# A change to a kernel

A Trainium2 kernel in raw Bass. Each change is traced through the code before it is run; then its result is given, and at the end why.

## The inputs

From the reference program:

~~~python
D_MODEL = 1024
BATCH = 1
SEQ = 256
DEPTH = 2
N_MIXERS = 2
N_CONV_LAYERS = (DEPTH + 1) // 2
N_MLA_LAYERS = DEPTH // 2
N_DENSE_LAYERS = (DEPTH + 1) // 2
N_MOE_LAYERS = DEPTH // 2
CONV_WIDTH = 3
N_HEADS = 8
QK_NOPE_DIM = 128
QK_ROPE_DIM = 64
QK_HEAD_DIM = QK_NOPE_DIM + QK_ROPE_DIM
V_HEAD_DIM = 128
Q_LORA_RANK = 384
KV_LORA_RANK = 256
ROPE_THETA = 10000.0
Q_BLOCK = 128
D_FF_DENSE = 2816
N_EXPERTS = 8
TOP_K = 2
D_FF_EXPERT = 2048
EPS = 1e-6
DEPTH_2 = 1
CHUNK = 64
MEM_LEN = 256
FOX_HEADS = 8
FOX_HEAD_DIM = 64
FOX_WIDTH = FOX_HEADS * FOX_HEAD_DIM
POOL_WIDTH = D_MODEL - FOX_WIDTH
POOL_WINDOWS = (2, 4, 8, 16)
POOL_GROUPS = len(POOL_WINDOWS)
POOL_GROUP_DIM = POOL_WIDTH // POOL_GROUPS
IN_COLS = 3 * FOX_WIDTH + POOL_WIDTH + FOX_HEADS
MEM_HEADS = 4
MEM_HEAD_DIM = 128
MEM_WIDTH = MEM_HEADS * MEM_HEAD_DIM
D_FF = ((-(-8 * D_MODEL // 3) + 255) // 256) * 256
_drawn_inputs = setup_inputs
def setup_inputs(seed=0):
    out = dict(first_inputs(seed))
    for name, value in second_inputs(seed + 1).items():
        if name != "x":
            out[name + "_2"] = value
    return out
def setup_inputs(seed=0):
    import zlib
    import numpy as np
    out = dict(_drawn_inputs(seed))
    spreads = {}
    factors = {'mla_q_a_norm': 8.0,
     'mla_kv_a_norm': 6.504,
     'mla_q_norm': 8.0,
     'mla_k_norm': 7.701,
     'g_q_fox_2': 6.218,
     'g_k_fox_2': 8.0,
     'g_mem_q_2': 8.0,
     'g_mem_kv_2': 8.0,
     'g_q_mem_2': 8.0,
     'g_k_mem_2': 8.0,
     'g_ffn_2': 8.0}
    for name, (base, spread) in spreads.items():
        noise = np.random.default_rng([zlib.crc32(name.encode()), seed]).standard_normal(out[name].shape)
        drawn = base * np.exp(spread * noise) if base else spread * noise
        out[name] = __import__('jax').numpy.asarray(drawn.astype(out[name].dtype))
    for name, factor in factors.items():
        out[name] = (out[name] * factor).astype(out[name].dtype)
    return out
~~~

## The kernel

This version passes the check below. Parts that the changes do not touch are left out, as marked.

~~~python
from contextlib import ExitStack
import concourse.bass as bass
import numpy as np
from concourse import mybir
P = 128
F32 = mybir.dt.float32
F32R = mybir.dt.float32r
I32 = mybir.dt.int32
ALU = mybir.AluOpType
ACT = mybir.ActivationFunctionType
AX = mybir.AxisListType
D = 1024
KD = D // P
T = 2
S = T * P
# ... lines 16 to 26 left out
QK = NOPE + ROPE
# ... lines 28 to 30 left out
E = 8
# ... lines 32 to 52 left out
C_IDENT, C_MASK, C_BEFORE, C_UPTO, C_ONES, C_IOTA, C_FREQ, C_TIE, C_ASIDE, C_SEL = np.cumsum(
    [0, P, 3 * P, P, P, P, P, ROPE // 2, E, 2 * T]).tolist()
C_END = C_SEL + FOX_HEADS * P
# ... lines 56 to 84 left out
GAIN_AT = {name: sum(n for _, n in GAINS[:i]) for i, (name, _) in enumerate(GAINS)}
N_GAINS = sum(n for _, n in GAINS)
def weight_stream(A):
# ... lines 88 to 99 left out
    first = []
# ... lines 101 to 137 left out
def build(nc, A, out, upto=None):
    slots_in = nc.dram_tensor("moe_slots_in", (SLOT_ROWS + 2 * S, D), F32, kind="Internal").ap()
    slots_out = nc.dram_tensor("moe_slots_out", (E, P, D), F32, kind="Internal").ap()
    first, last = weight_stream(A)
# ... lines 142 to 148 left out
    with ExitStack() as ctx:
        sems = {}
        def sem(name):
            if name not in sems:
                sems[name] = ctx.enter_context(nc.semaphore(name))
            return sems[name]
# ... lines 155 to 165 left out
        const = sb("const", [P, C_END])
# ... lines 167 to 171 left out
        rinv = sb("rinv", [P, T])
# ... lines 173 to 180 left out
        pos_i = sb("pos_i", [P, T], I32)
# ... lines 182 to 185 left out
        overflow = sb("overflow", [1, 1], I32)
        ident = const[:, C_IDENT:C_IDENT + P]
        mask = const[:, C_MASK:C_MASK + 3 * P]
        earlier = const[:, C_BEFORE:C_BEFORE + P]
        upto_now = const[:, C_UPTO:C_UPTO + P]
        ones = const[:, C_ONES:C_ONES + P]
        iota = const[:, C_IOTA:C_IOTA + P]
        M = {}
# ... lines 194 to 214 left out
               qk_ss=[P, T, 2 * HEADS], qk_root=[P, T, 2 * HEADS], qk_rinv=[P, T, 2 * HEADS])
        region(moe_g=[P, D], h=[P, T, D],
               gT_hi=([P, KD, P], F32R), gT_lo=([P, KD, P], F32R), e_act=[P, QUARTERS, HALF],
# ... lines 218 to 224 stand in the diff
        region(mem=[P, T, D])
        region(mkv=[P, T, 2 * MEM], **memory,
               z=[P, T, 3 * FOX + HALF], fqT=[P, FOX_HEADS, S], fkT=[P, FOX_HEADS // 2, S],
# ... lines 228 to 238 left out
        bank = [ctx.enter_context(nc.psum_tensor(f"bank{i}", [P, HALF], F32)) for i in range(8)]
# ... lines 240 to 247 left out
        W1, W2 = Stream("w1", first), Stream("w2", last)
# ... lines 249 to 258 left out
        def load_expert(c, e, first, view, k, n):
            slot = c % EXPERT_RING
            if first and c < RING:
                nc.sync.wait_ge(W1.low, MOE0 + c - RING + 1)
            elif first and c < EXPERT_RING:
# ... lines 264 to 272 left out
        def split_high(i, e, stream):
# ... lines 274 to 282 left out
            nc.scalar.activation(w_hi[:, slot, :n], raw_of(i, stream)[:, :n], ACT.Copy).then_inc(stream.high, 1)
        def split_low(i, e, stream):
            slot, n = i % RING, stream.size(i)
            nc.vector.wait_ge(stream.high, i + 1 + EXPERT_CHUNKS * e)
            nc.vector.tensor_tensor(w_lo[:, slot, :n], raw_of(i, stream)[:, :n], w_hi[:, slot, :n].bitcast(F32),
                                    ALU.subtract).then_inc(stream.low, 1)
# ... lines 289 to 299 left out
        def before(part, signal):
            times, by = gives[signal]
            names = list(by)
            return times * sum(by[n] for n in names[:names.index(part)])
# ... lines 304 to 331 left out
        def _(sp):
# ... lines 333 to 337 left out
            for i, (_, view, k, n) in enumerate(first[:min(ENDS1, MOE0)]):
                load(i, W1, view, k, n)
                if i == 1:
                    sp.dma_start(const[:, P:], A["shape_const"][:, P:]).then_inc(sem("loaded_const"), 16)
            if "moe" in parts:
                def store_rows(e):
                    sp.wait_ge(sem("moe_y"), 1 + e)
# ... lines 345 to 377 left out
            for half in range(2):
                sp.wait_ge(sem("x_updated"), before(parts[-1], "x_updated") + 2 * half + 2)
# ... lines 380 to 384 left out
        def _(pool):
# ... lines 386 to 418 left out
            small(forget_w[:, :, :], A["w_in_2"][0][:, 3 * FOX + HALF:].rearrange("(k p) h -> p k h", p=P), "forget")
            small(forget_b[:, :], A["b_forget_2"][0:1, :].partition_broadcast(P), "forget")
            if "moe" in parts:
# ... lines 422 to 429 stand in the diff
                for choice in range(2):
                    for t in range(T):
                        pool.indirect_dma_start(
                            slots_in[:, :], bass.IndirectOffsetOnAxis(ap=M["row_to"][:, choice, t:t + 1], axis=0),
                            M["h"][:, t, :], None).then_inc(sem("moe_dispatched"), 16)
                pool.wait_ge(sem("moe_rows_stored"), 16 * E)
                for choice in range(2):
                    for t in range(T):
                        pool.indirect_dma_start(
                            returned(choice, t), None, slots_out.rearrange("e p d -> (e p) d"),
                            bass.IndirectOffsetOnAxis(ap=M["row_from"][:, choice, t:t + 1], axis=0))\
                            .then_inc(sem("moe_returned"), 16)
            if "fox" in parts:
                pool.wait_ge(sem("x_updated"), before("moe", "x_updated") + 4)
# ... lines 444 to 455 left out
        def _(act):
# ... lines 457 to 468 left out
            def norm(p, src, ready, gname, hi, ss, rt, between=None):
                table(ACT.Sqrt)
                for b in range(4):
                    act.wait_ge(sem("xT_turned"), before(p, "xT_turned") + b + 1)
                    for j in range(2):
                        k = 2 * b + j
                        ins = A_(hi[:, k, :], bank[4 + b][:, j * S:(j + 1) * S], ACT.Copy, scale=g(gname, k))
                    ins.then_inc(sem("xT_high"), 1)
                if between:
                    between()
                act.wait_ge(sem(ready[1][0]), ready[1][1])
                mean_square(p, src, ss, rt)
            def mean_square(p, src, ss, rt):
# ... lines 482 to 485 left out
                A_(rt[:, :], ss[:, :], ACT.Sqrt, bias=eps[:, :], scale=1.0 / D).then_inc(sem("root"), 1)
            def ffn(p, w):
                first_chunk, hi = start_of[p + "_up"], M[p + "_hi"]
                norm(p, x, x_ready[p], GAIN_OF[p], xT_hi, sumsq, root)
                act.wait_ge(sem("rinv"), before(p, "rinv") + 1)
                turned = 0
                def act_high(group):
                    nonlocal turned
                    for j in range(FF_GROUPS[group][1] // S):
                        act.wait_ge(sem("act_turned"), before(p, "act_turned") + turned + 1)
                        b = 4 + 2 * (group % 2) + j
                        A_(hi[:, 2 * turned:2 * turned + 2, :].rearrange("p k s -> p (k s)"), bank[b][:, :],
                           ACT.Copy).then_inc(sem("act_high"), 1)
# ... lines 499 to 514 left out
            def attention(p, n_heads, blocks, scale, turn, value_part, filler=None):
                st, s_, p_, pT = M[p + "_st"], M[p + "_s"], M[p + "_p"], M[p + "_pT"]
                width = blocks[-1][1]
                def exps(h):
# ... lines 519 to 521 left out
                    for t, (a, b) in enumerate(blocks):
                        ins = A_(p_[:, h % 2, a:b], s_[:, a:b], ACT.Exp, bias=st[:, h % 2, 1, t:t + 1],
                                 scale=scale, accum_out=st[:, h % 2, 2, t:t + 1])
                    ins.then_inc(sem("exps_done"), 1)
                def copy_turned(h):
# ... lines 527 to 529 left out
                    A_(pT[:, h % 2, :], bank[7][:, :width], ACT.Copy).then_inc(sem("pT"), 1)
                def value_high(h):
                    act.wait_ge(sem("values_in_psum"), before(p, "values_in_psum") + h + 1)
                    dst, src = value_part(h, xT_hi)
                    A_(dst, src, ACT.Copy).then_inc(sem("value_high"), 1)
# ... lines 535 to 543 left out
            A_(gain[:, :KD], bank[0][:, :KD], ACT.Copy).then_inc(sem("gains_ready"), 1)
# ... lines 545 to 548 left out
            A_(gain[:, KD:], bank[7][:, KD:N_GAINS], ACT.Copy).then_inc(sem("gains_ready"), 1)
# ... lines 550 to 554 left out
            A_(nsin[:, :, :], sin[:, :, :], ACT.Copy, scale=-1.0).then_inc(sem("rope_tables"), 1)
            act.wait_ge(sem("gains_ready"), 2)
            act.wait_ge(sem("rinv"), before("conv", "rinv") + 1)
# ... lines 558 to 562 left out
            def conv_v_turned(half):
                for j in range(2):
                    act.wait_ge(sem("conv_v_turned"), 2 * half + j + 1)
                    k = 4 * half + 2 * j
                    A_(M["vT"][:, k:k + 2, 2:], bank[4 + j][:, :].rearrange("p (k s) -> p k s", k=2),
                       ACT.Copy).then_inc(sem("conv_vT"), 1)
# ... lines 569 to 586 left out
            if "mla" in parts:
                dn, q, kv, tmp = M["dn"], M["q"], M["kv"], M["tmp"]
                norm("mla", x, x_ready["mla"], GAIN_OF["mla"], xT_hi, sumsq, root)
                act.wait_ge(sem("rinv"), before("mla", "rinv") + 1)
# ... lines 591 to 597 left out
                for j in range(2):
                    used(w1, i + 2 * j + 1)
                    for t in range(T):
                        ins = A_(dn[:, t, j * n:(j + 1) * n], bank[2 * j + t][:, :n], ACT.Copy,
                                 scale=rinv[:, t:t + 1])
# ... lines 603 to 615 left out
                for t in range(T):
                    ins = A_(junk[:, t, Q_RANK + KV_RANK:DOWN_COLS], dn[:, t, Q_RANK + KV_RANK:], ACT.Square,
                             accum_out=M["rope_ss"][:, t:t + 1])
                ins.then_inc(sem("mla_rope_squares"), 1)
                act.wait_ge(sem("mla_rope_squares"), 1)
                for pair in range(HEADS // 2):
                    w1.ahead(start_of["mla_ukv"] + pair // 2)
                    act.wait_ge(sem("mla_kv_done"), pair + 1)
                    for h in (2 * pair, 2 * pair + 1):
                        for t in range(T):
                            ins = A_(junk[:, t, h * NOPE:(h + 1) * NOPE], kv[:, t, h * 2 * P:h * 2 * P + NOPE],
                                     ACT.Square, accum_out=M["qk_ss"][:, t, HEADS + h:HEADS + h + 1])
# ... lines 628 to 630 left out
                for t in range(T):
                    ins = A_(M["qk_root"][:, t, HEADS:], M["qk_ss"][:, t, HEADS:], ACT.Sqrt, bias=M["k_bias"][:, t:t + 1],
                             scale=1.0 / QK)
                ins.then_inc(sem("mla_qk_root"), 1)
                w1.ahead(start_of["mla_uq"])
                in_junk = D // QK
                for pair in range(UQ_GROUPS):
                    act.wait_ge(W1.used, start_of["mla_uq"] + pair + 1)
                    for t in range(T):
                        ins = A_(q[:, t, pair * 2 * QK:(pair + 1) * 2 * QK], bank[2 * (pair % 2) + t][:, :2 * QK], ACT.Copy,
                                 scale=M["c_rinv"][:, t:t + 1])
                    ins.then_inc(sem("mla_q_done"), 1)
                    act.wait_ge(sem("mla_q_done"), pair + 1)
                    for h in (2 * pair, 2 * pair + 1):
                        for t in range(T):
                            at_ = HALF + ((h - in_junk) * T + t) * QK
                            dst = junk[:, t, h * QK:(h + 1) * QK] if h < in_junk else tmp[:, at_:at_ + QK]
                            ins = A_(dst, q[:, t, h * QK:(h + 1) * QK], ACT.Square,
                                     accum_out=M["qk_ss"][:, t, h:h + 1])
                    ins.then_inc(sem("mla_q_squares"), 1)
                act.wait_ge(sem("mla_q_squares"), UQ_GROUPS)
                A_(M["qk_root"][:, :, :HEADS], M["qk_ss"][:, :, :HEADS], ACT.Sqrt, bias=eps[:, :], scale=1.0 / QK)\
                    .then_inc(sem("mla_qk_root"), 1)
                def turn(h):
                    act.wait_ge(sem("mla_nope_turned"), h + 1)
                    if h >= 2:
                        act.wait_ge(sem("scores_in_psum"), before("mla", "scores_in_psum") + h - 1)
                    A_(M["qkT"][:, h % 2, :S], bank[4][:, :S], ACT.Copy, scale=g("q_nope"))
                    A_(M["qkT"][:, h % 2, S:], bank[4][:, S:], ACT.Copy, scale=g("k_nope")).then_inc(sem("mla_qkT"), 1)
                def split_out(h):
                    w1.ahead(start_of["mla_out"] + h // 2 - AHEAD)
                attention("mla", HEADS, [(0, P), (P, 3 * P)], QK ** -0.5, turn,
                          lambda h, o: (o[:, h, :], bank[VALUE_BANKS[h % 2]][:, :S]), split_out)
                w1.ahead(start_of["mla_out"] + 3)
            if "moe" in parts:
                h_, rt, rc = M["h"], M["rt"], M["rc"]
# ... lines 667 to 676 stand in the diff
                    A_(dst.rearrange("p k s -> p (k s)"), bank[b][:, :], ACT.Copy).then_inc(sem("moe_job_high"), 1)
                def rows_high(number, b, half):
                    job_high(number, b, M["gT_hi"][:, 4 * half:4 * half + 4, :])
                def turn_high(number, quarter):
# ... lines 681 to 685 left out
                def expert(e):
# ... lines 687 to 704 left out
                    for half in range(2):
                        ins = A_(M["y"][:, half * HALF:(half + 1) * HALF], bank[half][:, :], ACT.Copy)
                    ins.then_inc(sem("moe_y"), 1)
                def expert_put(e, n, number, job, last):
                    for c in range(EXPERT_CHUNKS):
# ... lines 710 to 716 left out
                        if c == 22:
                            act.wait_ge(W1.used, MOE0 + c + EXPERT_CHUNKS * e)
                            if last:
                                act.wait_ge(sem("moe_rows_stored"), 16 * E)
                            else:
                                act.wait_ge(sem("moe_put"), 4 * n)
# ... lines 723 to 729 stand in the diff
                    expert(e)
                expert_put(E - 1, 0, FIRST_PUT, 1, True)
                act.wait_ge(sem("overflow_known"), 1)
# ... lines 733 to 741 left out
            if "fox" in parts:
# ... lines 743 to 745 left out
                norm("fox", x, x_ready["fox"], GAIN_OF["fox"], xT_hi, sumsq, root, lambda: w2.ahead(1 - AHEAD))
                act.wait_ge(sem("loaded_forget"), 32)
                A_(forget_hi[:, :, :], forget_w[:, :, :], ACT.Copy).then_inc(sem("forget_high"), 1)
                act.wait_ge(sem("rinv"), before("fox", "rinv") + 1)
                for j in range(2):
                    used(w2, 2 * j + 1)
                    for t in range(T):
                        ins = A_(z[:, t, j * HALF:(j + 1) * HALF], bank[2 * j + t][:, :], ACT.Copy,
                                 scale=rinv[:, t:t + 1])
                    ins.then_inc(sem("fox_qk_done"), 1)
                    if j == 0:
                        norm("memkv", M["mem"], mem_ready, "g_mem_kv", M["memT_hi"], M["m_ss"], M["m_root"])
# ... lines 758 to 762 left out
                A_(M["f_root"][:, :, :], M["f_ss"][:, :, :], ACT.Sqrt, bias=eps[:, :], scale=1.0 / FOX_DIM)\
                    .then_inc(sem("fox_qk_root"), 1)
                act.wait_ge(sem("forget_abs"), 1)
                A_(cs[:, 2, :, :], cs[:, 1, :, :], ACT.Exp).then_inc(sem("forget_exp"), 1)
                act.wait_ge(sem("forget_exp"), 1)
                A_(cs[:, 3, :, :], cs[:, 2, :, :], ACT.Ln, bias=ones[:, 0:1]).then_inc(sem("forget_ln"), 1)
                w2.ahead(start_of["mem_kv"] - 3)
                for k in range(FOX_HEADS // 2):
# ... lines 771 to 773 left out
                    for half in range(2):
                        rows_ = slice(FOX_DIM * half, FOX_DIM * (half + 1))
                        A_(M["fqT"][rows_, 2 * k + half, :], bank[4 + k % 2][rows_, :S], ACT.Copy,
                           scale=gain[rows_, GAIN_AT["g_q_fox"]:GAIN_AT["g_q_fox"] + 1])
# ... lines 778 to 783 left out
                def beside(h):
# ... lines 785 to 788 left out
                    if h < len(WINDOWS):
# ... lines 790 to 792 left out
                        A_(M["mixed"][:, :], bank[4][:, :S], ACT.Copy).then_inc(sem("pool_mixed_copied"), 1)
# ... lines 794 to 809 left out
                def turned_pairs(dst, gname, signal, name):
                    for k in range(MEM_HEADS // 2):
                        act.wait_ge(sem(signal), k + 1)
                        A_(dst[:, 2 * k:2 * k + 2, :], bank[4 + k][:, :].rearrange("p (h s) -> p h s", h=2), ACT.Copy,
                           scale=g(gname)).then_inc(sem(name), 1)
# ... lines 815 to 821 left out
            if "mem" in parts:
                mq = M["mq"]
                norm("mem", x, x_ready["mem"], GAIN_OF["mem"], xT_hi, sumsq, root)
                act.wait_ge(sem("rinv"), before("mem", "rinv") + 1)
# ... lines 826 to 840 left out
        def _(dve):
            V = nc.vector
            links = 0
            def link(ins):
                nonlocal links
                links += 1
                ins.then_inc(sem("vector_chain"), 1)
                dve.wait_ge(sem("vector_chain"), links)
# ... lines 849 to 860 left out
            def inverse(of, name, n, out_, in_):
                dve.wait_ge(sem(of), n)
                V.reciprocal(out_, in_).then_inc(sem(name), 1)
                dve.wait_ge(sem(name), n)
            def norm(p, between=None):
                norm_low(p, GAIN_OF[p], xT_lo, xT_hi)
                if between:
                    between()
                inverse("root", "rinv", before(p, "rinv") + 1, rinv[:, :], root[:, :])
            def residual(p, w, last_chunk, halves_apart=False):
                if not halves_apart:
                    w.ahead(last_chunk)
                for half in range(2):
# ... lines 874 to 879 left out
                    for t in range(T):
                        xs = x[:, t, half * HALF:(half + 1) * HALF]
                        V.tensor_tensor(xs, xs, bank[2 * t + half][:, :], ALU.add).then_inc(sem("x_updated"), 1)
                dve.wait_ge(sem("x_updated"), before(p, "x_updated") + 4)
            def ffn(p, w):
# ... lines 885 to 887 left out
                def act_low(group):
                    nonlocal turned
                    for j in range(FF_GROUPS[group][1] // S):
# ... lines 891 to 893 left out
                        V.tensor_tensor(lo[:, pair, :].rearrange("p k s -> p (k s)"), bank[b][:, :],
                                        hi[:, pair, :].bitcast(F32).rearrange("p k s -> p (k s)"),
                                        ALU.subtract).then_inc(sem("act_low"), 1)
# ... lines 897 to 913 left out
            def attention(p, n_heads, blocks, scale, turn, add_bias, value_part, filler=None):
# ... lines 915 to 932 left out
                def value_low(h):
# ... lines 934 to 936 left out
                    V.tensor_tensor(lo_, src, hi_.bitcast(F32), ALU.subtract).then_inc(sem("value_low"), 1)
# ... lines 938 to 982 left out
            def conv_taps(half):
# ... lines 984 to 999 left out
                V.tensor_tensor(M["yT_lo"][:, part, :], M["conv_y"][:, :, :], M["yT_hi"][:, part, :].bitcast(F32),
                                ALU.subtract).then_inc(sem("conv_y_low"), 1)
# ... lines 1002 to 1010 left out
            if "mla" in parts:
# ... lines 1012 to 1055 left out
                def rotate_queries(pair):
# ... lines 1057 to 1068 left out
                    if pair >= 2:
                        ins.then_inc(sem("mla_heads_ready"), 1)
                def scale_keys(t):
# ... lines 1072 to 1076 left out
                    if t == T - 1:
                        ins.then_inc(sem("mla_heads_ready"), 1)
# ... lines 1079 to 1088 left out
                def turn(h):
# ... lines 1090 to 1092 left out
                    if h >= 4:
                        dve.wait_ge(sem("scores_in_psum"), before("mla", "scores_in_psum") + h - 2)
# ... lines 1095 to 1099 left out
                def add_mask(h, s_):
                    for t, (a, b) in enumerate(((0, P), (P, 3 * P))):
                        ins = V.scalar_tensor_tensor(s_[:, a:b], bank[6][:, a:b], M["qk_rinv"][:, t, h:h + 1],
                                                     mask[:, a:b], ALU.mult, ALU.add)
# ... lines 1104 to 1106 left out
                attention("mla", HEADS, [(0, P), (P, 3 * P)], QK ** -0.5, turn, add_mask,
                          lambda h, o: (o[:, h, :], bank[VALUE_BANKS[h % 2]][:, :S]), split_out)
                residual("mla", w1, start_of["mla_out"] + 3, True)
            if "moe" in parts:
                rt, rc, slot_of, gate_of = M["rt"], M["rc"], M["slot_of"], M["gate_of"]
                dve.wait_ge(sem("router_high"), 1)
                V.tensor_tensor(router_lo[:, :, :], router[:, :, :], router_hi[:, :, :].bitcast(F32), ALU.subtract)\
                    .then_inc(sem("router_low"), 1)
# ... lines 1115 to 1121 stand in the diff
                dve.wait_ge(sem("moe_logits"), 1)
                L = [rt[:, j, :, :] for j in range(20)]
# ... lines 1124 to 1167 stand in the diff
                                              ALU.is_equal)
# ... lines 1169 to 1175 stand in the diff
                    link(V.scalar_tensor_tensor(L[14], per_expert, float(P), place_, ALU.mult, ALU.add))
                    link(V.tensor_tensor(L[15], L[13], L[14], ALU.add))
                    for choice, hot in ((0, L[5]), (1, L[9])):
                        ins = V.tensor_tensor(L[16 + choice], hot, L[15], ALU.mult)
                    link(ins)
                    for choice in range(2):
                        ins = V.tensor_reduce(row[:, choice, :], L[16 + choice], AX.X, ALU.max)
                    link(ins)
                    V.tensor_tensor(to, row, aside, ALU.min)
                    link(V.tensor_scalar(here, row, float(SLOT_ROWS - P) - 0.5, None, ALU.is_lt))
                    V.tensor_copy(M["row_to"][:, :, :], to)
                    link(V.scalar_tensor_tensor(from_, row, float(P), here, ALU.add, ALU.mult))
                    V.tensor_copy(M["row_from"][:, :, :], from_).then_inc(sem("moe_rows_known"), 1)
                def job_low(n_high, b, lo, hi):
                    dve.wait_ge(sem("moe_job_high"), n_high + 1)
                    V.tensor_tensor(lo.rearrange("p k s -> p (k s)"), bank[b][:, :],
                                    hi.bitcast(F32).rearrange("p k s -> p (k s)"), ALU.subtract)\
                        .then_inc(sem("moe_drained"), 1)
                def rows_low(n_high, b, half):
                    part = slice(4 * half, 4 * half + 4)
                    job_low(n_high, b, M["gT_lo"][:, part, :], M["gT_hi"][:, part, :])
# ... lines 1197 to 1199 left out
                def put_copy(number, job):
                    dve.wait_ge(sem("moe_job"), number + job + 1)
                    V.tensor_copy(M["put"][:, :], bank[6][:, :S]).then_inc(sem("moe_drained"), 1)
# ... lines 1203 to 1210 left out
                def expert(e):
                    n_high = first_job(e, TURNED_JOBS)
                    for c in range(EXPERT_CHUNKS):
# ... lines 1214 to 1221 left out
                        if c == 15:
                            turn_low(n_high + 1, 1)
                            rows_low(n_high + 2, 4, 0)
                        if c == 16:
                            rows_low(n_high + 3, 5, 1)
# ... lines 1227 to 1229 left out
                def take_back(choice, t):
                    dve.wait_ge(sem("moe_returned"), 16 * 2 * T)
                    V.scalar_tensor_tensor(x[:, t, :], returned(choice, t), M["mix"][:, choice, t:t + 1],
                                           x[:, t, :], ALU.mult, ALU.add).then_inc(sem("moe_taken_back"), 1)
                def put_add(e, n, half, signal, last=False):
                    if not (last and half == 0):
                        dve.wait_ge(sem("moe_added"), 4 * n + 2 * half)
                    for t in range(T):
                        dve.wait_ge(sem("moe_put"), 4 * n + 2 * half + t + 1)
                        xs = x[:, t, half * HALF:(half + 1) * HALF]
                        V.scalar_tensor_tensor(xs, bank[4 + 2 * half + t][:, :], gate_of[:, t, bass.ds(e, 1)], xs,
                                               ALU.mult, ALU.add).then_inc(sem(signal), 1)
                def expert_put(e, n, number, job, n_high, last):
                    for c in range(EXPERT_CHUNKS):
# ... lines 1244 to 1254 left out
                        if last:
                            if c == 1:
                                pick(E - 1)
                            if c == 4:
                                put_copy(number, 0)
                            if c in (18, 19, 20, 21):
# ... lines 1261 to 1275 stand in the diff
                dve.wait_ge(sem("overflow_known"), 1)
                over = dve.value_load(overflow[0:1, 0:1], min_val=0, max_val=1)
                with dve.If(over > 0):
                    with dve.Fori(E, 2 * E) as e:
# ... lines 1280 to 1283 left out
                        rows_low(n_high, 6, 0)
                        rows_low(n_high + 1, 7, 1)
# ... lines 1286 to 1290 left out
                V.memset(M["most"][:, 1:2], 0.0).then_inc(sem("x_updated"), 2)
                put_add(E - 1, over * E, 1, "x_updated")
                dve.wait_ge(sem("x_updated"), before("moe", "x_updated") + 4)
            if "fox" in parts:
                z, cs = M["z"], M["cs"]
                w2.ahead(-AHEAD)
                norm("fox", lambda: w2.ahead(1 - AHEAD))
                dve.wait_ge(sem("forget_high"), 1)
                V.tensor_tensor(forget_lo[:, :, :], forget_w[:, :, :], forget_hi[:, :, :].bitcast(F32), ALU.subtract)\
# ... lines 1300 to 1302 left out
                inverse("root", "rinv", before("memkv", "rinv") + 1, M["m_rinv"][:, :], M["m_root"][:, :])
# ... lines 1304 to 1307 left out
                for t in range(T):
                    dve.wait_ge(sem("fox_head_squares"), t + 1)
                    V.tensor_reduce(M["f_ss"][:, t, :],
                                    M["fox_tmp"][:, t * 2 * FOX:(t + 1) * 2 * FOX].rearrange("p (h d) -> p h d", h=2 * FOX_HEADS),
                                    AX.X, ALU.add).then_inc(sem("fox_sums"), 1)
# ... lines 1313 to 1365 left out
                def memory_sums(j):
                    dve.wait_ge(sem("mem_head_squares"), j + 1)
                    V.tensor_reduce(M["mh_ss"][:, j, :, :].rearrange("p t h -> p (t h)"),
                                    M["mem_tmp"][:, :T * MEM].rearrange("p (h d) -> p h d", d=MEM_DIM),
                                    AX.X, ALU.add).then_inc(sem("mem_sums"), 1)
# ... lines 1371 to 1392 left out
        def _(pe):
            mm, turn_ = nc.tensor.matmul, nc.tensor.transpose
# ... lines 1395 to 1462 left out
            def norm(p, src, ready):
                for b in range(4):
                    if b in (0, 2):
                        pe.wait_ge(sem(ready[b // 2][0]), ready[b // 2][1])
                    for k in (2 * b, 2 * b + 1):
                        for t in range(T):
                            at_ = ((k % 2) * T + t) * P
                            ins = turn_(bank[4 + b][:, at_:at_ + P], src[:, t, k * P:(k + 1) * P], ident)
                    ins.then_inc(sem("xT_turned"), 1)
# ... lines 1472 to 1562 left out
            if "mla" in parts:
# ... lines 1564 to 1601 left out
                def turn(h):
                    pe.wait_ge(sem("mla_heads_ready"), max(h // 2, 1))
# ... lines 1604 to 1618 left out
                def score(h):
# ... lines 1620 to 1622 left out
                    for t, (a, keys) in enumerate(((0, P), (P, S))):
                        tok = slice(t * P, (t + 1) * P)
                        mm(bank[6][:, a:a + keys], qk[:, tok], qk[:, S:S + keys], start=True, stop=False)
                        ins = mm(bank[6][:, a:a + keys], rq[:, tok], rk[:, :keys], start=False, stop=True)
                    ins.then_inc(sem("scores_in_psum"), 1)
                def value(h):
                    if h == 0:
                        pe.wait_ge(sem("mla_q_done"), UQ_GROUPS)
                    if h >= 2:
                        pe.wait_ge(sem("value_low"), before("mla", "value_low") + h - 1)
# ... lines 1633 to 1635 left out
                    mm(b[:, :S], v[:, 0, :], pT[:, :S], start=True, stop=False)
                    mm(b[:, P:S], v[:, 1, :], pT[:, S:], start=False, stop=True).then_inc(sem("values_in_psum"), 1)
                CAUSAL = [(0, P), (P, 2 * P), (2 * P, 3 * P)]
                attention("mla", HEADS, CAUSAL, turn, score, value, out_beside("mla", W1))
                out_rest("mla", W1, KD // 2, HEADS)
            if "moe" in parts:
                norm("moe", x, x_ready["moe"])
                pe.wait_ge(sem("router_low"), 1)
                for k in range(KD):
                    pe.wait_ge(sem("xT_low"), before("moe", "xT_low") + k // 2 + 1)
# ... lines 1646 to 1650 left out
                    ins = turn_(bank[0][:, S + t * E:S + (t + 1) * E], M["logitsT"][:, t * P:(t + 1) * P], ident[:E, :E])
                ins.then_inc(sem("moe_logits"), 1)
                pe.wait_ge(sem("moe_chosen"), 1)
                chosen = M["rt"][:, 8, :, :]
# ... lines 1655 to 1662 stand in the diff
                    for k in range(4):
                        feat = slice((4 * half + k) * P, (4 * half + k + 1) * P)
                        for t in range(T):
                            ins = mm(b[:, k * P:(k + 1) * P], M["h"][:, t, feat], pick_[:, t, :],
# ... lines 1667 to 1688 left out
                def up(e, together):
# ... lines 1690 to 1695 left out
                    for quarter in range(QUARTERS):
# ... lines 1697 to 1700 left out
                        if quarter < QUARTERS - 1:
                            ins.then_inc(sem("moe_up_done"), 1)
                        if quarter == 2:
                            pe.wait_ge(sem("moe_silu_done"), QUARTERS + QUARTERS * e)
# ... lines 1705 to 1712 stand in the diff
                                pe.wait_ge(sem("moe_y"), 1 + e)
                            ins = product(quarter, k, wh, wl, quarter)
                        ins.then_inc(W1.used, 1)
                    if not first:
# ... lines 1717 to 1722 left out
                    for c in range(FE // 256):
                        if c in (0, 2, 4, 6):
                            pe.wait_ge(sem("moe_drained"), number + (1, 2, 5, 6)[c // 2])
# ... lines 1726 to 1728 left out
                def scatter(half, t):
                    mm(bank[4 + 2 * half + t][:, :], put[:, t * P:(t + 1) * P], M["y"][:, half * HALF:(half + 1) * HALF],
                       start=True, stop=True).then_inc(sem("moe_put"), 1)
                def expert_put(e, n, number, job, last):
                    pe.wait_ge(sem("moe_y"), E + 2 * n)
# ... lines 1734 to 1742 left out
                    pe.wait_ge(sem("moe_drained"), number + job)
                    up(e, 4)
                    turn_act(e, 1, 4)
                    for c in range(FE // 256):
                        if c in (0, 1, 4, 5):
                            pe.wait_ge(sem("moe_drained"), number + job + by_half(c)[1] + 1)
# ... lines 1749 to 1752 left out
                        if c == 6:
                            pe.wait_ge(sem("moe_y"), E + 2 * n + 1)
                            for t in range(T):
                                scatter(0, t)
                def scatter_right(n):
                    pe.wait_ge(sem("moe_y"), E + 2 * n + 2)
                    for t in range(T):
                        scatter(1, t)
                pe.wait_ge(sem("moe_h"), T)
# ... lines 1762 to 1767 stand in the diff
                pe.wait_ge(sem("moe_drained"), FIRST_PUT)
                expert_put(E - 1, 0, FIRST_PUT, 1, True)
                pe.wait_ge(sem("overflow_known"), 1)
                over = pe.value_load(overflow[0:1, 0:1], min_val=0, max_val=1)
                with pe.If(over > 0):
                    with pe.Fori(E, 2 * E) as e:
# ... lines 1774 to 1776 left out
                        pe.wait_ge(sem("moe_drained"), number)
# ... lines 1778 to 1780 left out
                        pe.wait_ge(sem("moe_drained"), number + 2)
# ... lines 1782 to 1784 left out
            if "fox" in parts:
                z, cs = M["z"], M["cs"]
                norm("fox", x, x_ready["fox"])
# ... lines 1788 to 1794 left out
                norm("memkv", M["mem"], mem_ready)
# ... lines 1796 to 1878 left out
                def value(h):
# ... lines 1880 to 1884 left out
                    mm(b[:, P:S], v[:, 1, :], pT[:, S:], start=False, stop=True).then_inc(sem("values_in_psum"), 1)
# ... lines 1886 to 1928 left out
def layout(inputs):
    const, bands = shape_constants()
    arrays = {n: np.ascontiguousarray(a) for n, a in inputs.items()}
    return arrays | {"shape_const": const, "shape_bands": bands, "shape_blank": np.zeros((P, D), np.float32)}
def kernel(**inputs):
# ... lines 1934 to 1937 left out
    A = {n[3:]: nc.dram_tensor(n, a.shape, mybir.dt.from_np(a.dtype), kind="ExternalInput").ap()
# ... lines 1939 to 1942 left out
~~~

## The check

Each version is built for the chip and then run in the instruction-level simulator with its race detector on. The run must end, and the outputs must be finite and agree with the reference within bounds. A version can fail by a data race, a semaphore race, a deadlock, NaN or inf, wrong values, a read of memory that it has not written, or a refusal by the build. The simulator fills memory that was never written with NaN and refuses most reads of bytes that still belong to an earlier tile.

## Change 1, to the kernel above

~~~diff
--- before.py
+++ after.py
@@ -218,7 +218,8 @@
                eT_hi=([P, FE // P, P], F32R), eT_lo=([P, FE // P, P], F32R), y=[P, D], rows_in=[P, D], back=[P, 2 * T - 1, D],
                pick=[P, T, P], put=[P, S], logitsT=[E, S], rt=[P, 20, T, E], rc=[P, 8, T],
                slot_of=[P, T, 2 * E], gate_of=[P, T, 2 * E], most=[P, 2],
-               row_f=[P, 4, 2, T], row_to=([P, 2, T], I32), row_from=([P, 2, T], I32), mix=[P, 2, T])
+               row_f=[P, 4, 2, T], row_to=([P, 2, T], I32), row_from=([P, 2, T], I32), mix=[P, 2, T],
+               ahead_of=[P, T, E, E], least=[P, E, E])
         memory = dict(memT_hi=([P, KD, S], F32R), memT_lo=([P, KD, S], F32R), m_ss=[P, T], m_root=[P, T],
                       m_rinv=[P, T], mh_ss=[P, 2, T, MEM_HEADS], mh_root=[P, 2, T, MEM_HEADS],
                       mh_rinv=[P, 2, T, MEM_HEADS], mem_st=[P, 2, 4, 2])
@@ -422,8 +423,13 @@
                 pool.wait_ge(W1.high, start_of["ffn1_up"] + 4)
                 for e in range(1, E):
                     small(slots_in[e * P:(e + 1) * P, :], A["shape_blank"], "blank")
-                pool.wait_ge(sem("x_updated"), before("mla", "x_updated") + 4)
+                pool.wait_ge(sem("mla_heads_ready"), 1)
                 small(M["moe_g"][:, :], A["norm_ffn"][1:2, :].partition_broadcast(P), "moe_g")
+                pool.wait_ge(sem("loaded_moe_g"), 16)
+                pool.wait_ge(sem("rinv"), before("moe", "rinv") + 1)
+                nc.gpsimd.tensor_scalar(M["h"][:, 0, :], x[:, 0, :], rinv[:, 0:1], None, ALU.mult).then_inc(sem("moe_scaled"), 1)
+                pool.wait_ge(sem("moe_scaled"), 1)
+                nc.gpsimd.tensor_tensor(M["h"][:, 0, :], M["h"][:, 0, :], M["moe_g"][:, :], ALU.mult).then_inc(sem("moe_h"), 1)
                 pool.wait_ge(sem("moe_rows_known"), 1)
                 pool.wait_ge(sem("moe_h"), T)
                 pool.wait_ge(sem("loaded_blank"), 16 * (E - 1))
@@ -667,10 +673,10 @@
                 act.wait_ge(sem("loaded_router"), 16)
                 A_(router_hi[:, :, :], router[:, :, :], ACT.Copy).then_inc(sem("router_high"), 1)
                 norm("moe", x, x_ready["moe"], GAIN_OF["moe"], xT_hi, sumsq, root)
+                A_(M["y"][:, :], const[:, :D], ACT.Copy, scale=0.0).then_inc(sem("moe_y"), 1)
                 act.wait_ge(sem("moe_logits_ready"), 1)
                 for t in range(T):
-                    ins = A_(rt[:, 1, t, :], rt[:, 0, t, :], ACT.Exp, bias=rc[:, 0, t:t + 1],
-                             accum_out=rc[:, 1, t:t + 1])
+                    ins = A_(rt[:, 1, t, :], rt[:, 0, t, :], ACT.Exp, bias=rc[:, 0, t:t + 1])
                 ins.then_inc(sem("moe_exp"), 1)
                 def job_high(number, b, dst):
                     act.wait_ge(sem("moe_job"), number + 1)
@@ -723,7 +729,6 @@
                             A_(M["y"][:, :HALF], bank[0][:, :], ACT.Copy).then_inc(sem("moe_y"), 1)
                     act.wait_ge(W1.used, MOE0 + EXPERT_CHUNKS + EXPERT_CHUNKS * e)
                     A_(M["y"][:, HALF:], bank[1][:, :], ACT.Copy).then_inc(sem("moe_y"), 1)
-                A_(M["y"][:, :], const[:, :D], ACT.Copy, scale=0.0).then_inc(sem("moe_y"), 1)
                 rows_high(0, 6, 0)
                 rows_high(1, 7, 1)
                 with act.Fori(0, E - 1) as e:
@@ -1115,7 +1120,13 @@
                 def copy_product():
                     dve.wait_ge(sem("moe_product"), 1)
                     V.tensor_copy(M["logitsT"][:, :], bank[0][:E, :S]).then_inc(sem("moe_product_copied"), 1)
-                norm("moe", copy_product)
+                def tie_order():
+                    ties = const[:, C_TIE:C_TIE + E]
+                    link(V.tensor_tensor(M["least"][:, :, :], ties.unsqueeze(1).broadcast_to([P, E, E]),
+                                         ties.unsqueeze(2).broadcast_to([P, E, E]), ALU.subtract))
+                    V.tensor_scalar(M["least"][:, :, :], M["least"][:, :, :], 0.5, 1e-37, ALU.is_lt, ALU.mult)
+                    copy_product()
+                norm("moe", tie_order)
                 def normed(t):
                     V.scalar_tensor_tensor(M["h"][:, t, :], x[:, t, :], rinv[:, t:t + 1], M["moe_g"][:, :],
                                            ALU.mult, ALU.mult).then_inc(sem("moe_h"), 1)
@@ -1124,44 +1135,26 @@
                 R = [rc[:, j, :] for j in range(8)]
                 def wide_(c):
                     return per_feature(c, E)
+                logits = bank[0][:, S:S + T * E].rearrange("p (t e) -> p t e", t=T)
+                ahead_of, least, rank, chosen = M["ahead_of"], M["least"], L[3], L[8]
+                def pairs(v, axis):
+                    return v.unsqueeze(axis).broadcast_to([P, T, E, E])
                 for t in range(T):
-                    ins = V.tensor_scalar(L[0][:, t, :], bank[0][:, S + t * E:S + (t + 1) * E], rinv[:, t:t + 1], None,
-                                          ALU.mult)
+                    ins = V.tensor_scalar(L[0][:, t, :], logits[:, t, :], rinv[:, t:t + 1], None, ALU.mult)
                 link(ins)
-                link(V.tensor_reduce(R[2], L[0], AX.X, ALU.max))
-                V.tensor_scalar(R[0], R[2], -1.0, None, ALU.mult).then_inc(sem("moe_logits_ready"), 1)
+                link(V.tensor_tensor(ahead_of[:, :, :, :], pairs(L[0], 2), pairs(L[0], 3), ALU.subtract))
+                link(V.tensor_tensor(ahead_of[:, :, :, :], ahead_of[:, :, :, :], pairs(least[:, :, :], 1), ALU.is_ge))
+                link(V.tensor_reduce(rank, ahead_of[:, :, :, :], AX.X, ALU.add))
+                V.tensor_scalar(chosen, rank, 1.5, None, ALU.is_lt).then_inc(sem("moe_chosen"), 1)
+                dve.wait_ge(sem("moe_chosen"), 1)
+                V.tensor_scalar(L[7], chosen, -4.0 * P, 4.0 * P, ALU.mult, ALU.add)
+                link(V.tensor_scalar(L[5], rank, 0.5, None, ALU.is_lt))
                 dve.wait_ge(sem("loaded_moe_g"), 16)
-                normed(0)
-                dve.wait_ge(sem("moe_exp"), 1)
-                link(V.reciprocal(R[3], R[1]))
-                link(V.tensor_tensor(L[2], L[1], wide_(R[3]), ALU.mult))
-                ties = const[:, C_TIE:C_TIE + E].unsqueeze(1).broadcast_to([P, T, E])
-                p_at = L[2]
-                for n, (best, hot) in enumerate(((R[4], L[5]), (R[5], L[9]))):
-                    link(V.tensor_reduce(best, p_at, AX.X, ALU.max))
-                    link(V.tensor_tensor(L[3], p_at, wide_(best), ALU.is_equal))
-                    link(V.tensor_tensor(L[4], L[3], ties, ALU.mult))
-                    link(V.tensor_reduce(R[6], L[4], AX.X, ALU.max))
-                    link(V.tensor_tensor(hot, L[4], wide_(R[6]), ALU.is_equal))
-                    if n == 0:
-                        link(V.scalar_tensor_tensor(L[6], L[5], -2.0, L[2], ALU.mult, ALU.add))
-                        p_at = L[6]
-                V.tensor_tensor(L[8], L[5], L[9], ALU.add).then_inc(sem("moe_chosen"), 1)
-                link(V.tensor_tensor(L[7], L[5], L[9], ALU.add))
-                link(V.tensor_tensor(R[7], R[4], R[5], ALU.add))
-                link(V.reciprocal(R[6], R[7]))
-                link(V.tensor_tensor(L[10], L[7], L[2], ALU.mult))
-                for choice in range(2):
-                    V.tensor_tensor(M["mix"][:, choice, :], R[4 + choice], R[6], ALU.mult)
-                for n in range(2):
-                    link(V.tensor_tensor(gate_of[:, :, n * E:(n + 1) * E], L[10], wide_(R[6]), ALU.mult))
                 normed(1)
                 dve.wait_ge(sem("moe_placed"), 1)
                 place = bank[1][:, :T * E]
-                link(V.tensor_scalar(L[11], place.rearrange("p (t e) -> p t e", t=T), 1.0, None, ALU.add))
-                link(V.tensor_tensor(L[12], L[11], L[7], ALU.mult))
-                V.tensor_scalar(slot_of[:, :, :E], L[12], -1.0, None, ALU.add)
-                link(V.tensor_scalar(slot_of[:, :, E:2 * E], L[12], -1.0 - P, None, ALU.add))
+                place_ = place.rearrange("p (t e) -> p t e", t=T)
+                link(V.tensor_tensor(slot_of[:, :, :E], place_, L[7], ALU.add))
                 def pick(e):
                     for t in range(T):
                         ins = V.tensor_scalar(M["pick"][:, t, :], iota, slot_of[:, t, bass.ds(e, 1)], None,
@@ -1169,7 +1162,6 @@
                     ins.then_inc(sem("moe_pick"), 1)
                 def rows_of_choices():
                     per_expert = iota[:, :E].unsqueeze(1).broadcast_to([P, T, E])
-                    place_ = place.rearrange("p (t e) -> p t e", t=T)
                     row, to, here, from_ = (M["row_f"][:, j, :, :] for j in range(4))
                     aside = const[:, C_ASIDE:C_ASIDE + 2 * T].rearrange("p (c t) -> p c t", c=2)
                     V.tensor_scalar(L[13], place_, float(P) - 0.5, float(4 * SLOT_ROWS), ALU.is_gt, ALU.mult)
@@ -1261,15 +1253,36 @@
                                 take_back((c - 18) // 2, (c - 18) % 2)
                                 dve.wait_ge(sem("moe_taken_back"), c - 17)
                     put_add(e, n, 0, "moe_added", last)
+                def below_best():
+                    link(V.tensor_reduce(R[2], L[0], AX.X, ALU.max))
+                    V.tensor_scalar(R[0], R[2], -1.0, None, ALU.mult).then_inc(sem("moe_logits_ready"), 1)
+                    V.tensor_tensor(L[9], chosen, L[5], ALU.subtract)
+                    link(V.tensor_scalar(slot_of[:, :, E:2 * E], slot_of[:, :, :E], -float(P), None, ALU.add))
+                def gates():
+                    dve.wait_ge(sem("moe_exp"), 1)
+                    link(V.tensor_tensor(L[2], L[1], chosen, ALU.mult))
+                    link(V.tensor_reduce(R[1], L[2], AX.X, ALU.add))
+                    link(V.reciprocal(R[3], R[1]))
+                    for n in range(2):
+                        ins = V.tensor_tensor(gate_of[:, :, n * E:(n + 1) * E], L[2], wide_(R[3]), ALU.mult)
+                    link(ins)
+                    for choice, hot in ((0, L[5]), (1, L[9])):
+                        ins = V.tensor_tensor(L[18 + choice], hot, gate_of[:, :, :E], ALU.mult)
+                    link(ins)
+                    for choice in range(2):
+                        ins = V.tensor_reduce(M["mix"][:, choice, :], L[18 + choice], AX.X, ALU.add)
+                    link(ins)
                 pick(0)
+                below_best()
                 rows_of_choices()
+                rows_low(0, 6, 0)
                 w1.ahead(MOE0)
                 dve.wait_ge(sem("moe_counted"), 1)
-                link(V.tensor_reduce(M["most"][:, 0:1], bank[2][:, :E], AX.X, ALU.max))
+                link(V.tensor_reduce(M["most"][:, 0:1], bank[4][:, :E], AX.X, ALU.max))
                 V.tensor_scalar(overflow[:, :], M["most"][0:1, 0:1], float(P) + 0.5, None, ALU.is_gt)\
                     .then_inc(sem("overflow_known"), 1)
-                rows_low(0, 6, 0)
                 rows_low(1, 7, 1)
+                gates()
                 with dve.Fori(0, E - 1) as e:
                     expert(e)
                 expert_put(E - 1, 0, FIRST_PUT, 1, FIRST_PUT, True)
@@ -1655,8 +1668,6 @@
                 mm(bank[1][:, 0:E], earlier, chosen[:, 0, :], start=True, stop=True)
                 mm(bank[1][:, E:2 * E], ones, chosen[:, 0, :], start=True, stop=False)
                 mm(bank[1][:, E:2 * E], earlier, chosen[:, 1, :], start=False, stop=True).then_inc(sem("moe_placed"), 1)
-                mm(bank[2][:, :E], ones, chosen[:, 0, :], start=True, stop=False)
-                mm(bank[2][:, :E], ones, chosen[:, 1, :], start=False, stop=True).then_inc(sem("moe_counted"), 1)
                 pick_, put = M["pick"], M["put"]
                 gth, gtl, eth, etl = M["gT_hi"], M["gT_lo"], M["eT_hi"], M["eT_lo"]
                 def gather(b, half):
@@ -1705,8 +1716,10 @@
                             turn_act(e, 0, together)
                 def expert(e, first):
                     number = first_job(e, TURNED_JOBS)
-                    pe.wait_ge(sem("moe_drained"), number)
+                    pe.wait_ge(sem("moe_drained"), number - 1 if first else number)
                     for k in range(KD):
+                        if first and k == KD // 2:
+                            pe.wait_ge(sem("moe_drained"), number)
                         wh, wl = weights(W1, MOE0 + k, e)
                         for quarter in (2, 3, 0, 1):
                             if k == 0 and quarter == 0 and not first:
@@ -1762,6 +1775,8 @@
                 pe.wait_ge(sem("moe_pick"), 1)
                 gather(bank[6], 0)
                 gather(bank[7], 1)
+                mm(bank[4][:, :E], ones, chosen[:, 0, :], start=True, stop=False)
+                mm(bank[4][:, :E], ones, chosen[:, 1, :], start=False, stop=True).then_inc(sem("moe_counted"), 1)
                 expert(0, True)
                 with pe.Fori(1, E - 1) as e:
                     expert(e, False)
~~~

### Trace

1. Hunks in order.
- The moe `region` gains `ahead_of=[P,T,E,E]` (512 bytes per partition) and `least=[P,E,E]` (256 bytes).
- Pool loads `moe_g` after `mla_heads_ready` 1 instead of after the mla `x_updated`, then makes `h[:,0,:]` in two instructions, using a new semaphore `moe_scaled` and one `moe_h` increment.
- ACT zeroes `y` directly after `norm`, and its Exp loses `accum_out`.
- DVE: `tie_order` fills `least` inside the norm. Top-2 is now a rank by pairwise comparison, the slot formula changes, and the gates move to the end.
- DVE order becomes pick, below_best, rows_of_choices, rows_low(0), ahead, count, rows_low(1), gates.
- PE counts into bank 4 after both gathers. Expert 0 waits for `moe_drained` in two stages.

2. Operand forms. `pairs(L[0],2)` and `pairs(L[0],3)` are [P,T,E,E] with zero steps, so three free dimensions. The Trainium skill describes the tensor_tensor layout as three 3-D patterns and an operand as a start address with up to four step/count pairs, and T,E,E fits. `pairs(least,1)` fits too. The `tensor_reduce` over X gives [P,T,E], which is the shape of `L[3]`. `slot_of` reads one PSUM input (`place_`) and one SBUF input, within the one-PSUM-input rule. The Pool operands `x`, `rinv`, `h`, `moe_g` are all SBUF.

3. Is the ranking right? The old code took the maximum of `ties` among equals, so a larger tie value wins.
- `least[e,f] = ties[f]-ties[e]`, then `(… < 0.5)*1e-37`. Where f has the larger tie, least is 0, and an equal logit counts f as ahead. Otherwise least is 1e-37, a normal fp32 number, and only a strictly larger logit counts.
- For f=e, 0 >= 1e-37 is false.
- `ahead_of[t,e,f]` is L0[f]-L0[e] compared with least, and its sum over f is the rank of e. Ranks 0 and 1 are `L[5]` and `L[9] = chosen - L[5]`. These are the same choices as before, save where different logits round to equal probabilities, which is rare.

4. Slots. `L[7] = chosen*(-512)+512`: 0 if chosen, 512 otherwise. The slot is place when chosen, otherwise at least 512, and `iota` holds 0..127, so an unchosen token never matches. The second half subtracts 128: unchosen stays at or above 384, chosen with place below 128 goes negative, and place 128..255 maps to 0..127. The same picks result as with the old -1 marking.

5. Gates. Exp gives `L[1]`; `L[2]=L[1]*chosen`, `R[1]` is its sum, `R[3]` the reciprocal. The softmax denominator cancels in p/(p1+p2), so the value is the same. `mix` is the sum over experts of hot*gate, one nonzero term. `rt` has 20 rows, so `L[19]` exists, and `L[16]`, `L[17]` are not overwritten. `R[1]` has no ACT writer any more.

6. Chains between DVE instructions. Each dependent pair is linked: diff, compare, reduce. `chosen` is followed by `dve.wait_ge(sem("moe_chosen"), 1)`. `L[7]` is unlinked, but `L[5]` after it is linked and VectorE is strict FIFO, so `L[7]` is finished by then. `L[9]` is issued before a linked instruction and read in rows_of_choices afterwards. The second write of `least` is followed by the inverse and its wait on `rinv`, and then by links, before its reader. `R[0]` is signalled by `moe_logits_ready`, its only new consumer being the ACT Exp.

7. Is there a wait cycle?
- DVE reaches `moe_chosen`; PE places; DVE picks and then signals `moe_logits_ready`.
- ACT was waiting there; it does Exp, then rows_high(0) after `moe_job` 1.
- PE needs only `moe_pick` and `moe_h` 2. One `moe_h` comes from `normed(1)`, the other from Pool after `rinv`.
- DVE rows_low(0) needs ACT high 1. `moe_counted` needs PE past both gathers, and neither waits on DVE's drain.
- gates waits `moe_exp`, already passed before rows_high. The Pool wait for `loaded_moe_g` follows its own DMA, and `rinv` does not depend on anything that Pool issues after that DMA.
No cycle appears in the printed lines. The body of `w1.ahead` is left out, but it does not sit before anything ACT needs first.

8. Bank 4. Its former content is the moe norm's turned x, read by ACT and DVE before `xT_low`, which the router product waits for. So the count write is ordered. The next bank 4 writer is expert 0's `up`, after the k loop. At k=4 PE waits `moe_drained` 2, signalled by rows_low(1), issued after the linked reduce of `bank[4]`. Ordered.

9. Banks 0 to 3 for expert 0. With two earlier jobs, `number` is 2 and PE starts at `moe_drained` 1. rows_low(0) comes after rows_of_choices, whose reads of `place_` from bank 1 are linked, and the logits in bank 0 were read long before. Bank 2 no longer holds counts. k 0..3 reads half 0 of `gT`, k 4..7 half 1, and the second wait stands exactly at `KD // 2`. `first_job` itself is not printed; the old wait for both halves at `number` supports 2.

10. The early zero of `y`. ACT is past `xT_turned`, so PE has left mla, and past `x_ready["moe"]`, so DVE's residual is finished. `const[:, :D]` ends at column 1024, where `C_FREQ` starts, in loaded constants. The total of `moe_y` is unchanged: the zero write is still the first increment, so `1 + e` means what it did. SP may store the zero block sooner; ACT's next `y` write keeps its guard in an unprinted line.

11. Pool's product. x was final before `rinv`, since root derives from it, and DVE writes x again only after `moe_returned` or `moe_put`, both behind `moe_h` 2. Between Pool's two instructions stands `pool.wait_ge(sem("moe_scaled"), 1)`. No wait on `moe_h` at 1 is printed, so two incrementing engines create no ambiguity. (x*rinv)*g matches the old fused order.

12. `moe_g` loaded early. Its bytes lie first in the moe region, presumably over mla buffers. PE's `turn(h)` waits `max(h // 2, 1)`, so value 1 covers the keys and heads 0 to 3, values 2 and 3 the later pairs. At value 1 the down projection `dn` should have been consumed: its rope part by the key rotation, its ranks by the turns before uq. But q, tmp, kv values and qkT are still live. Which name lies at the region's start is left out. If it is `dn` ([P,2,704], 5632 bytes), the 4096 bytes of `moe_g` fit inside it. That stays open but plausible.

13. Space. Growth is 768 bytes in one overlay; the total cannot be formed. `tie_order` runs after norm_low, so `least` overwrites only finished mla data.

14. Weighing. Arithmetic, bank reuse and waits close. The riskiest new access is the `moe_g` DMA over mla memory, guarded only by `pool.wait_ge(sem("mla_heads_ready"), 1)`. If the layout were unfavourable, a data race would be met first; the order of `turn` waits suggests a deliberate threshold. The forecast is a pass.

Verdict before the run: it passes the check (chance of passing: 75 in 100).

### Result

The version passed the check. It also gave the right result on a Trainium2 chip.

## Why change 1 passed

A near version failed with a data race:

~~~text
RaceCondition: Single-core race (core 0)
READ(rt) without proper synchronization with prior op WRITE(rt) which is DVE instruction #351, but this READ is only synchronized with DVE instructions through #350.
Prior Instruction I-2950 : DVE TensorScalarPtr wait:S[moe_chosen]>=1 out=[dt.float32@rt_set+112:[[320, 128], [1, 16]]] in=[dt.float32@rt_set+128:[[320, 128], [1, 16]], -512, 512] op0=AluOpType.mult reverse0=False op1=AluOpType.add reverse1=False apply_transpose=False is_tensor_scalar_addr=False is_scalar_tensor_tensor=False is_tensor_tensor_scan=False negate_second_output=False 
[cut]
~~~

From that version to this one:

~~~diff
--- before.py
+++ after.py
@@ -1149,5 +1149,5 @@
                 dve.wait_ge(sem("moe_chosen"), 1)
                 V.tensor_scalar(L[7], chosen, -4.0 * P, 4.0 * P, ALU.mult, ALU.add)
-                V.tensor_scalar(L[5], rank, 0.5, None, ALU.is_lt)
+                link(V.tensor_scalar(L[5], rank, 0.5, None, ALU.is_lt))
                 dve.wait_ge(sem("loaded_moe_g"), 16)
                 normed(1)
@@ -1278,10 +1278,10 @@
                 rows_low(0, 6, 0)
                 w1.ahead(MOE0)
+                dve.wait_ge(sem("moe_counted"), 1)
+                link(V.tensor_reduce(M["most"][:, 0:1], bank[4][:, :E], AX.X, ALU.max))
+                V.tensor_scalar(overflow[:, :], M["most"][0:1, 0:1], float(P) + 0.5, None, ALU.is_gt)\
+                    .then_inc(sem("overflow_known"), 1)
                 rows_low(1, 7, 1)
                 gates()
-                dve.wait_ge(sem("moe_counted"), 1)
-                link(V.tensor_reduce(M["most"][:, 0:1], bank[2][:, :E], AX.X, ALU.max))
-                V.tensor_scalar(overflow[:, :], M["most"][0:1, 0:1], float(P) + 0.5, None, ALU.is_gt)\
-                    .then_inc(sem("overflow_known"), 1)
                 with dve.Fori(0, E - 1) as e:
                     expert(e)
@@ -1776,6 +1776,6 @@
                 gather(bank[6], 0)
                 gather(bank[7], 1)
-                mm(bank[2][:, :E], ones, chosen[:, 0, :], start=True, stop=False)
-                mm(bank[2][:, :E], ones, chosen[:, 1, :], start=False, stop=True).then_inc(sem("moe_counted"), 1)
+                mm(bank[4][:, :E], ones, chosen[:, 0, :], start=True, stop=False)
+                mm(bank[4][:, :E], ones, chosen[:, 1, :], start=False, stop=True).then_inc(sem("moe_counted"), 1)
                 expert(0, True)
                 with pe.Fori(1, E - 1) as e:
~~~

The place most easily broken is the read of `L[7]` in `link(V.tensor_tensor(slot_of[:, :, :E], place_, L[7], ALU.add))`. Its writer `V.tensor_scalar(L[7], chosen, -4.0 * P, 4.0 * P, ALU.mult, ALU.add)` signals nothing, and it is issued after the `moe_chosen` wait. What orders it is the next DVE instruction, `link(V.tensor_scalar(L[5], rank, 0.5, None, ALU.is_lt))`: it increments `vector_chain` and the queue waits for it. VectorE is strict FIFO, so `L[7]` is written by then.

The near version has no `link` there. Its message names I-2950, with constants -512 and 512, input at element 128 (8 times 16, `L[8]`, `chosen`) and output at 112 (7 times 16, `L[7]`). That is DVE #351, while the read is synchronized only through #350, likely the write of `chosen` covered by `moe_chosen`. The reading instruction is cut; likely it is the `slot_of` add.

The deciding rule is in the message and on the Trainium skill's vector engine page: program order and the DRAIN do not make a same-engine read after a write safe. In the kernel before the change `L[7]` had its own `link`. What the near version would return on a chip is not run.

The trace in hindsight. The forecast was right. Step 6 decided it: "`L[7]` is unlinked, but `L[5]` after it is linked", the very `link` that the near version lacks. Recounted: `ahead_of` is 2*8*8*4 = 512 bytes, `least` 256, `dn` 2*704*4 = 5632, and `C_FREQ` is 8*128 = 1024.

Step 12 rested on a guess about the left-out layout under `moe_g`; the pass settles it for this build in the simulator, and the right result on the chip agrees. Step 9 took the value of `first_job` from the old wait, step 7 left the body of `w1.ahead` open, and step 10 left the guard of the next `y` write to an unprinted line. The runs showed no failure from any of these. Step 14 named `moe_g` as riskiest, while the near run broke at `L[7]`.

To carry over. When a chain of DVE instructions is shortened, check for each unlinked write that its own signal, or that of a DVE compute instruction issued after it (linked or not), is waited for before the first reader, or that an explicit drain stands between; a wait on an earlier instruction such as `moe_chosen` does not cover it.
